# A change to a kernel

A Trainium2 kernel in raw Bass. Each change is traced through the code before it is run; then its result is given, and at the end why.

## The inputs

From the reference program:

~~~python
D_MODEL = 1024
BATCH = 1
SEQ = 256
DEPTH = 2
DEC_BATCH = 1
DEC_SEQ = 64
PAST_LEN = 256
CHUNK = 64
D_PLE = 256
N_ATT = (DEPTH + 1) // 2
N_REC = DEPTH // 2
HEAD_DIM = 64
FOX_HEADS = 8
Q_BLOCK = 128
SWA_HEADS = 8
SWA_KV_HEADS = 2
SWA_GROUP = SWA_HEADS // SWA_KV_HEADS
WINDOW = 128
WINDOW_CHUNKS = WINDOW // CHUNK
ML_HEADS = 4
ML_QK = 128
ML_V = 256
D_FF = 4096
CONV_W = 3
EPS = 1e-6
NEG = -1e30
ATT_SIZES = (FOX_HEADS * HEAD_DIM, FOX_HEADS * HEAD_DIM, FOX_HEADS * HEAD_DIM, FOX_HEADS, SWA_HEADS * HEAD_DIM, SWA_KV_HEADS * HEAD_DIM, SWA_KV_HEADS * HEAD_DIM)
REC_SIZES = (ML_HEADS * ML_QK, ML_HEADS * ML_QK, ML_HEADS * ML_V, ML_HEADS, ML_HEADS, ML_HEADS * ML_V)
ATT_IN = 3 * FOX_HEADS * HEAD_DIM + FOX_HEADS + SWA_HEADS * HEAD_DIM + 2 * SWA_KV_HEADS * HEAD_DIM
REC_IN = 2 * ML_HEADS * ML_QK + 2 * ML_HEADS * ML_V + 2 * ML_HEADS
ATT_OUT = (FOX_HEADS + SWA_HEADS) * HEAD_DIM
REC_OUT = ML_HEADS * ML_V
~~~

The reference program's inputs, by name, type and shape:

~~~text
x_prompt: float32 [1, 256, 1024]
x_sample: float32 [1, 64, 1024]
p_prompt: float32 [2, 1, 256, 256]
p_sample: float32 [2, 1, 64, 256]
cache_fox_k: float32 [1, 1, 256, 8, 64]
cache_fox_v: float32 [1, 1, 256, 8, 64]
cache_fox_logf: float32 [1, 1, 256, 8]
cache_swa_k: float32 [1, 1, 128, 2, 64]
cache_swa_v: float32 [1, 1, 128, 2, 64]
state_mlstm_c: float32 [1, 1, 4, 128, 256]
state_mlstm_n: float32 [1, 1, 4, 128]
state_mlstm_m: float32 [1, 1, 4]
state_ffn_conv: float32 [2, 1, 2, 4096]
ln_mix_pre: float32 [2, 1024]
ln_mix_post: float32 [2, 1024]
ln_ffn_pre: float32 [2, 1024]
ln_ffn_post: float32 [2, 1024]
w_att_in: float32 [1, 1024, 2312]
fox_fb: float32 [1, 8]
swa_sink: float32 [1, 8]
w_att_out: float32 [1, 1024, 1024]
w_rec_in: float32 [1, 1024, 3080]
rec_ig_b: float32 [1, 4]
rec_fg_b: float32 [1, 4]
rec_norm: float32 [1, 1024]
w_rec_out: float32 [1, 1024, 1024]
w_ffn_up: float32 [2, 1024, 8192]
ffn_conv_w: float32 [2, 3, 4096]
ffn_conv_b: float32 [2, 4096]
w_ffn_down: float32 [2, 4096, 1024]
w_ple: float32 [2, 256, 1024]
w_ple_gate: float32 [2, 1024, 1024]
~~~

## The kernel

This version passes the check below. Parts that the changes do not touch are left out, as marked.

~~~python
from contextlib import ExitStack
import concourse.bass as bass
from concourse import mybir
ACT = mybir.ActivationFunctionType
ALU = mybir.AluOpType
F32 = mybir.dt.float32
F32R = mybir.dt.float32r
X = mybir.AxisListType.X
P = 128
D = 1024
KT = D // P
TP, TS = 256, 64
T = TP + TS
# ... lines 14 to 18 left out
MH, DK, DV = 4, 128, 256
EPS = 1e-6
# ... lines 21 to 26 stand in the diff
REC_COLS = [{"q": 0, "k": 512, "v": 1024, "og": 2056}[kind] + P * j for kind, j in REC_UNITS]
REC_AT = {unit: i for i, unit in enumerate(REC_UNITS)}
UNITS, at = {}, 0
# ... lines 30 to 103 left out
    banks, turn, last, previous = [], [0, 0], {}, []
# ... lines 105 to 112 left out
        last[b] = n
# ... lines 114 to 122 left out
def encoder_step(nc, I, O):
    ctx = ExitStack()
    with ctx:
# ... lines 126 to 128 left out
        def sem(name):
            if name not in made:
                made[name] = ctx.enter_context(nc.semaphore(name))
            return made[name]
# ... lines 133 to 142 left out
        def scratch(name, shape, dt=F32):
            n = 4
            for s in shape[1:]:
                n *= s
            a = cursor[0]
            cursor[0] += (n + 31) // 32 * 32
            assert cursor[0] <= scr1, (name, cursor[0] - scr1)
            return nc_at(name, shape, dt, offset=a)
        xtok = scratch("xtok", [P, 3, D])
        petok = scratch("petok", [P, 2, 3, 256])
# ... lines 153 to 159 left out
        S_sb = scratch("S_sb", [P, 2, 1088])
        kcdup = scratch("kcdup", [P, 2, P])
        PTs = scratch("PTs", [P, 384])
# ... lines 163 to 172 left out
        Stok = scratch("Stok", [P, 3, 256])
# ... lines 174 to 176 left out
        Vtok = scratch("Vtok", [P, 3, 512])
        Ktok = scratch("Ktok", [P, 3, 512])
# ... lines 179 to 197 left out
        Vaug = scratch("Vaug", [P, MH, 3, DV + 1])
        Kg = scratch("Kg", [P, MH, 3, P])
        Dm = scratch("Dm", [P, MH, 448])
        Pm = scratch("Pm", [P, 2, 448])
        MT = scratch("MT", [P, 448])
# ... lines 203 to 211 stand in the diff
        yf = {n: scratch("y_" + n, [P, 2, 3]) for n in ("den", "r", "ss", "v", "w", "f")}
        Cp = nc_at("Cp", [P, MH, DV + 1], F32, offset=base + FT * T * 4 + 24 * T * 4)
        xT = sb("xT", [P, KT, T])
        hH = sb("hH", [P, KT, T], F32R)
        hL = sb("hL", [P, KT, T], F32R)
        mix = sb("mix", [P, KT, T])
        sqb = sb("sqb", [P, KT, T])
# ... lines 219 to 232 left out
        PC = sb("PC", [P, 2, P])
# ... lines 234 to 241 left out
        ident = sb("ident", [P, P])
# ... lines 243 to 256 left out
        def gid(name, i=0):
            return GROUPS[name, i]
        def gbank(g):
            return bank[BANKS[g]]
        def done(g):
            return bank_done[BANKS[g]]
        READ = {}
        def read_by(name, signal, n, earlier=0):
# ... lines 265 to 295 left out
        for gi in range(len(GROUPS)):
# ... lines 297 to 303 left out
        def bank_full(eng, g, it=0):
# ... lines 305 to 313 left out
                eng.wait_ge(sem("sq"), 8 * NORMS[stage] + j + 1)
                if n:
                    eng.wait_ge(sem("sq_added"), added(stage, n))
                ops.tensor_tensor(sqb[:, base, :], sqb[:, base, :], sqb[:, j, :], ALU.add).then_inc(sem("sq_added"), 1)
# ... lines 318 to 322 left out
        def _(sp):
# ... lines 324 to 333 left out
            for l in range(2):
# ... lines 335 to 340 left out
                with sp.Fori(0, FT // 2) as it:
                    for s in range(4):
# ... lines 343 to 346 left out
                        dst = raw[:, u % R, :].rearrange("p (k c) -> p k c", k=KT)
                        sp.dma_start(dst, src).then_inc(raw_landed[u % R], 16)
                u0 = UNITS[f"down{l}"]
                with sp.Fori(0, KT) as it:
                    for s in range(4):
                        u = u0 + s
                        sp.wait_ge(lo_ready, it * 4 + (u - R + 1))
                        src = I["w_ffn_down"][l][s * D:(s + 1) * D, bass.ds(it * P, P)].rearrange("(k p) c -> p k c", p=P)
                        dst = raw[:, u % R, :].rearrange("p (k c) -> p k c", k=KT)
# ... lines 356 to 360 left out
            for half in range(2):
                c = y_columns(half)
                for t in range(3):
                    sp.wait_ge(sem("ytok"), 3 * half + t + 1)
                    dst = O["y_prompt"][0, t * P:t * P + P] if t < 2 else O["y_sample"][0]
# ... lines 366 to 372 left out
        def _(pool):
            g = nc.gpsimd
            ch = sem("const_step")
# ... lines 376 to 414 left out
            pool.dma_start(sinkb[:], I["swa_sink"][0:1, :].to_broadcast([P, NH])).then_inc(ld_band, 16)
            for l in range(2):
                pool.dma_start(petok[:, l, 0:2, :], I["p_prompt"][l, 0].rearrange("(t p) d -> p t d", p=P)).then_inc(ld_pe, 16)
                pool.dma_start(petok[0:TS, l, 2, :], I["p_sample"][l, 0]).then_inc(ld_pe, 16)
            for i, nm in enumerate(("w_att_in", "w_rec_in")):
                c = (1536, 2048)[i]
                pool.dma_start(wnr[:, i], I[nm][0][:, c:c + 8].rearrange("(k p) c -> p k c", p=P)).then_inc(sem("ld_narrow"), 16)
# ... lines 422 to 427 stand in the diff
            pool.dma_start(bcol[0:4, 2:3], I["rec_fg_b"].rearrange("a h -> h a"), allow_slow_non_contiguous=True).then_inc(sem("ld_bias"), 16)
# ... lines 429 to 432 left out
            for i, nm in enumerate(("ln_mix_pre", "ln_mix_post", "ln_ffn_pre", "ln_ffn_post")):
# ... lines 434 to 439 left out
            def store(dst, src, short_rows=False):
                pool.dma_start(dst, src, allow_slow_non_contiguous=short_rows).then_inc(st, 16)
                n_st[0] += 1
            for l in range(2):
                if l == 0:
                    def spread_queries(s):
# ... lines 446 to 448 left out
                        g.tensor_copy(QB[64:128, s, 64:128], mix[64:128, tile, TP:T]).then_inc(sem("queries"), 1)
                    pool.wait_ge(sem("in_read0"), 1)
                    for group in range(2):
                        for half in range(2):
                            g.tensor_copy(kdup[64 * half:64 * half + 64, group, :], kplain[64 * group:64 * group + 64, :]).then_inc(sem("keys_doubled"), 1)
# ... lines 454 to 456 left out
                    store(O["s_swa_k"][0, 0, 0:64].rearrange("p h d -> p (h d)"), kcs[64:128, :])
                    store(O["s_swa_v"][0, 0, 0:64].rearrange("p h d -> p (h d)"), vcs[64:128, :])
                    pool.wait_ge(sem("lf_tok"), 1)
                    store(O["p_fox_logf"][0, 0].rearrange("(t p) h -> p t h", p=P), lftok[:, 0:2, :])
                    store(O["s_fox_logf"][0, 0], lftok[0:TS, 2, :])
                    for s in range(5, 8):
# ... lines 463 to 471 stand in the diff
                    g.memset(wide[:].bitcast(F32), 0.0)
                    g.memset(selM[:].bitcast(F32), 0.0).then_inc(sem("M_zero"), 1)
                    pool.dma_start(C[:, :, 0:DV], I["state_mlstm_c"][0, 0].rearrange("h k v -> k h v")).then_inc(sem("ld_state"), 16)
                    pool.dma_start(C[:, :, DV:DV + 1], I["state_mlstm_n"][0, 0].rearrange("h (k a) -> k h a", a=1),
                                   allow_slow_non_contiguous=True).then_inc(sem("ld_state"), 16)
                    pool.dma_start(m0[:], I["state_mlstm_m"][0].to_broadcast([P, MH])).then_inc(sem("ld_state"), 16)
# ... lines 478 to 490 stand in the diff
                        if e[0] == "W":
# ... lines 492 to 494 left out
                            g.tensor_tensor(mix[:, h, TP:T], mix[:, h, TP:T], sdec[:, h, :], ALU.mult).then_inc(sem("q_scaled"), 1)
                        elif e[0] == "Y":
                            h = e[1]
                            pool.wait_ge(sem("Yvar"), h + 1)
                            g.tensor_tensor(yf["w"][:, h % 2, :], yf["v"][:, h % 2, :], cst[:, 2:5], ALU.pow).then_inc(sem("Yroot"), 1)
                    pool.wait_ge(sem("C_new"), MH)
# ... lines 501 to 509 left out
                inverse_rms(f"ffnpre{l}")
# ... lines 511 to 519 stand in the diff
                    store(O["p_ml_n"][0, 0].rearrange("h (k a) -> k h a", a=1), Cp[:, :, DV:DV + 1], True)
                def ffn_round(it):
                    for s in range(2):
                        pool.wait_ge(sem(f"gelu{l}"), it * 2 + (s + 1))
                        pool.wait_ge(sem(f"us{l}"), it * 2 + (s + 1))
                        g.tensor_tensor(fb[:, s, 0:TP], cv[:, s, 0:TP], us[:, s, 0:TP], ALU.mult)
                        g.tensor_tensor(fb[:, s, TP:T], cv[:, s, TP + 2:T + 2], us[:, s, TP:T], ALU.mult)
                        tail = gp[:, s, 192:324].rearrange("p (b r) -> p b r", b=2)[:, :, 64:66]
                        dst = cs[:, :, bass.ds(it * 2 + s, 1)].rearrange("p (b r) j -> p b (r j)", b=2)
                        g.tensor_copy(dst, tail).then_inc(sem(f"f{l}"), 1)
# ... lines 530 to 541 left out
        def _(pe):
            mmul = nc.tensor.matmul
            trans = nc.tensor.transpose
# ... lines 545 to 562 left out
                        pe.wait_ge(sem("sq"), 8 * NORMS[summed] + k - 1)
# ... lines 564 to 582 left out
            def stats(stage):
                base = ADDED[stage][0] - 1
                pe.wait_ge(sem("sq_added"), added(stage, len(ADDED[stage])))
                tile_sums(base, base == 0)
                pe.wait_ge(sem("sq"), 8 * NORMS[stage] + KT)
                tile_sums(KT - 1, False, True)
            def spread_rms(stage):
                for t, (t0, n) in enumerate(TOK):
                    pe.wait_ge(sem("diag"), 3 * NORMS[stage] + t + 1)
                    m = mmul(bank[5][:, t0:t0 + n], ones[:], diag[:, t, P - n:P], start=True, stop=True)
                m.then_inc(sem("rms_rows"), 1)
# ... lines 594 to 604 stand in the diff
                gi = gid("par", i)
                bank_free(pe, gi)
                trans(gbank(gi)[:, 0:n], rows[0:n, l, :], ident[0:n, 0:n]).then_inc(done(gi), 1)
            for i in range(WARM):
                mmul(bank[7][:, 0:P], ones[:], ident[:], start=True, stop=True)
            pe.wait_ge(sem("ld_x"), 48)
# ... lines 611 to 617 stand in the diff
                if j >= 3:
                    for i in range(3):
                        mmul(bank[7][:, 0:P], ones[:], ident[:], start=True, stop=True)
            def narrow(l):
# ... lines 622 to 627 left out
                weights = wide if l else wide0
# ... lines 629 to 648 left out
            def input_attention():
# ... lines 650 to 653 left out
                for name, i in attention_events():
# ... lines 655 to 662 left out
                    elif name == "pe":
                        if i == 0:
# ... lines 665 to 671 stand in the diff
                        narrow(0)
# ... lines 673 to 688 left out
            def turn_cache(j):
# ... lines 690 to 697 left out
                m.then_inc(done(gi), 1)
            def turn_forget():
# ... lines 700 to 704 left out
                for t in range(2):
                    m = trans(gbank(gi)[0:8, 64 + t * P:64 + (t + 1) * P], clf[:, t, :], ident[:])
                m.then_inc(done(gi), 1)
            def turn_tok(name, i):
                gi = gid(name, i)
# ... lines 710 to 717 stand in the diff
                if s:
# ... lines 719 to 734 left out
                if fox:
                    for t in range(2):
                        for half in range(2):
                            hf, h = 64 * half, 2 * p + half
# ... lines 739 to 742 left out
                for t in range(2):
                    for half in range(2):
                        hf = 64 * half
# ... lines 746 to 751 left out
                mmul(bank[6][:, w:w + TS], QB[:, s, :], k[:, TP:T], start=False, stop=True, skip_group_check=True).then_inc(sem("s_done"), 1)
            def turn_weights(s):
                b = s % 2
                for half in range(2):
                    gi = gid(("pt_e", "pt_o")[half], s)
                    bank_free(pe, gi)
                    pe.wait_ge(sem("p_ready"), 5 * s + 2 * half + 2)
                    for i, c in enumerate((0, P, 2 * P)):
                        m = trans(gbank(gi)[:, i * P:(i + 1) * P], S_sb[:, b, 384 * half + c:384 * half + c + P], ident[:])
                    m.then_inc(done(gi), 1)
                gi = gid("pt_s", s)
                bank_free(pe, gi)
                pe.wait_ge(sem("p_ready"), 5 * s + 5)
# ... lines 765 to 771 stand in the diff
                bank_free(pe, gi)
# ... lines 773 to 775 left out
                c = [(2 * p + half) * 64 if fox else P + (p // 2) * 64 for half in range(2)]
                V = Vtok if fox else Stok
                for t in range(2):
                    for half in range(2):
                        hf, W = 64 * half, (PTe, PTo)[half]
# ... lines 781 to 796 stand in the diff
                bank_free(pe, gi)
                pe.wait_ge(sem("Kg"), MH)
                pe.wait_ge(sem("vtok_read"), 8)
                for t in range(2):
                    m = mmul(gbank(gi)[:, 0:DV + 1], Kg[:, h, t, :], Vaug[:, h, t, :], start=t == 0, stop=t == 1)
                m.then_inc(done(gi), 1)
            def input_recurrent():
                for e in recurrent_events():
# ... lines 805 to 816 left out
                    elif name == "rows":
# ... lines 818 to 825 stand in the diff
                        gi = gid("spread", h)
# ... lines 827 to 833 stand in the diff
                        bank_free(pe, gi)
                        pe.wait_ge(sem("in_read1"), REC_AT["k", h] + 1)
# ... lines 836 to 849 stand in the diff
                        pe.wait_ge(sem("in_read1"), REC_AT["v", 2 * h + 1] + 1)
                        for i, tiles in enumerate(((0, 1), (2,))):
# ... lines 852 to 860 stand in the diff
                        b = h % 2
                        pe.wait_ge(sem("vtok_read"), 2 * h + 2)
                        pe.wait_ge(sem("M_init"), 1)
# ... lines 864 to 870 stand in the diff
                            if t == 2:
# ... lines 872 to 892 stand in the diff
                else:
# ... lines 894 to 901 left out
                if l == 1:
                    prompt_state(0)
                    pe.wait_ge(sem("C_new"), MH)
# ... lines 905 to 984 left out
        def _(act):
            A = nc.scalar.activation
# ... lines 987 to 989 left out
            def hi(u, it=None):
# ... lines 991 to 999 left out
                A(wh[:, u % R, :], raw[:, u % R, :], ACT.Copy).then_inc(hi_ready, 1)
            def prenorm(l, j, col):
                A(hH[:, j, :], xT[:, j, :], ACT.Copy, scale=NC[:, l, col + j:col + j + 1]).then_inc(sem("h_hi"), 1)
                A(sqb[:, j, :], xT[:, j, :], ACT.Square).then_inc(sem("sq"), 1)
            def tok_copy(name, i):
                gi = gid(name, i)
                b = gbank(gi)
# ... lines 1007 to 1014 stand in the diff
                    act.wait_ge(sem("s_moved"), 5 * s + i + 1)
                    A(S_sb[:, b, c:c + w], S_sb[:, b, c:c + w], ACT.Exp, scale=-1.0, bias=nmax[:, b, i:i + 1],
                      accum_out=aden[:, b, i:i + 1]).then_inc(sem("s_exp"), 1)
                if s < 4:
                    act.wait_ge(sem("sink_in"), s + 1)
                    A(es[:, b, :], dm[:, b, :], ACT.Exp).then_inc(sem("sink_exp"), 1)
            def pt_copy(s):
                gi = gid("pt_e", s)
                bank_full(act, gi)
                if s:
                    act.wait_ge(done(gid("o", s - 1)), s)
                A(PTe[:], gbank(gi)[:, 0:384], ACT.Copy).then_inc(sem("pt_e"), 1)
                gi = gid("pt_s", s)
# ... lines 1028 to 1034 stand in the diff
                A(OH[:, K_ORDER[s], :], gbank(gi)[:, 0:T], ACT.Copy).then_inc(sem("o_hi0"), 1)
            def input_attention():
                for j in range(KT):
                    act.wait_ge(sem("x_in"), j + 1)
                    if j == 0:
                        act.wait_ge(sem("par_in"), 1)
                    A(hH[:, j, :], xT[:, j, :], ACT.Copy, scale=NC[:, 0, 64 + j:65 + j]).then_inc(sem("h_hi"), 1)
# ... lines 1042 to 1044 left out
                for j in range(KT):
                    A(sqb[:, j, :], xT[:, j, :], ACT.Square).then_inc(sem("sq"), 1)
# ... lines 1047 to 1052 left out
                for r0 in range(0, P, 32):
                    ins = A(selR[r0:r0 + 8, :], ident[0:8, 0:8], ACT.Copy)
# ... lines 1055 to 1086 left out
            def input_recurrent():
                u0 = UNITS["in1"]
                act.wait_ge(sem("M_zero"), 1)
                for i, (part, c) in enumerate(((wnH, 0), (wnH, 4), (wnL, 0), (wnL, 4))):
                    ins = A(wide[:, :, 32 * i:32 * i + 4], part[:, :, c:c + 4].bitcast(F32), ACT.Copy)
# ... lines 1092 to 1094 left out
                for e in recurrent_events():
                    name, a = e[0], e[1:]
                    if name == "unit":
                        i = a[0]
                        hi(u0 + i + R)
                        if i == 3:
                            act.wait_ge(sem("lf_abs"), 2)
                            A(zl, zl, ACT.Exp, scale=-1.0).then_inc(sem("lf_exp"), 1)
                            act.wait_ge(sem("lf_exp"), 2)
                            A(zl, zl, ACT.Ln, bias=cst[0:4, 1:2]).then_inc(sem("lf_ln"), 1)
                        elif i == 4:
                            act.wait_ge(sem("mu_ready"), 1)
                            A(NM[0:4, :], mu, ACT.Copy, scale=-1.0).then_inc(sem("mu_hi"), 1)
# ... lines 1108 to 1110 left out
                            A(sig[:, j, :], sig[:, j, :], ACT.Sigmoid).then_inc(sem("og"), 1)
# ... lines 1112 to 1118 stand in the diff
                        for part, dst in ((32, zf), (96, zl), (64, zi)):
                            ins = A(dst, gbank(gi)[part:part + 4, 0:T], ACT.Copy)
                        ins.then_inc(sem("z_parts"), 1)
                    elif name == "spread":
# ... lines 1123 to 1125 left out
                        act.wait_ge(sem("rows_read"), 1)
# ... lines 1127 to 1134 stand in the diff
                        gi = gid("ktok", h)
# ... lines 1136 to 1143 stand in the diff
                        gi = gid("vtok", 2 * h)
                        bank_full(act, gi)
# ... lines 1146 to 1161 stand in the diff
                            act.wait_ge(sem("mo_f"), j + 1)
                            A(OH[:, j, :], obuf[:, v, :], ACT.Copy).then_inc(sem("o_hi1"), 1)
            hi(0)
            for l in range(2):
# ... lines 1166 to 1169 left out
                for i in range(8):
                    gi = gid(f"out{l}", i)
                    bank_full(act, gi)
                    A(sqb[:, i, :], gbank(gi)[:, 0:T], ACT.Square).then_inc(sem("sq"), 1)
                    A(mix[:, i, :], gbank(gi)[:, 0:T], ACT.Copy, scale=NC[:, l, 72 + i:73 + i]).then_inc(sem("mixed"), 1)
# ... lines 1175 to 1193 left out
                def ffn_round(it, first=False):
# ... lines 1195 to 1198 left out
                    for s in range(2):
# ... lines 1200 to 1203 left out
                        A(cv[:, s, :], gp[:, s, 2:T + 4], ACT.Identity, scale=PC[:, l, bass.ds(j + 64, 1)],
                          bias=PC[:, l, bass.ds(j + 96, 1)]).then_inc(sem(f"cv{l}"), 1)
# ... lines 1206 to 1220 left out
                            A(sqb[:, i, :], gbank(gi)[:, 0:T], ACT.Square).then_inc(sem("sq"), 1)
# ... lines 1222 to 1263 left out
        def _(dve):
# ... lines 1265 to 1305 left out
            def scaled(l, i, dst, rows=slice(0, P), factor=None, src_rows=None, last=True, name=None):
                sr = src_rows or rows
                src = gbank(gid(name or f"in{l}", i))[sr, 0:T]
                if factor is None:
                    ins = V.tensor_tensor(dst, src, rstd[sr, :], ALU.mult)
                else:
                    ins = V.scalar_tensor_tensor(out=dst, in0=src, scalar=factor, in1=rstd[sr, :], op0=ALU.mult, op1=ALU.mult)
# ... lines 1313 to 1341 left out
            def scores_moved(s):
# ... lines 1343 to 1349 left out
                for i, (bk, c0, c, w) in enumerate(pieces(s)):
                    if i % 2 == 0:
                        dve.wait_ge(sem("s_done"), 3 * s + i // 2 + 1)
                    V.tensor_tensor_reduce(out=S_sb[:, b, c:c + w], in0=bank[bk][:, c0:c0 + w], in1=masks[i], scale=-1.0,
                                           scalar=3e38 if fox else nsink5[:, s, i:i + 1], op0=ALU.add, op1=ALU.min,
                                           accum_out=nmax[:, b, i:i + 1]).then_inc(sem("s_moved"), 1)
# ... lines 1356 to 1358 left out
            def normalise(s):
# ... lines 1360 to 1367 left out
                for i, (_, _, c, w) in enumerate(pieces(s)):
                    V.tensor_scalar(S_sb[:, b, c:c + w], S_sb[:, b, c:c + w], ainv[:, b, i:i + 1], None, ALU.mult).then_inc(sem("p_ready"), 1)
            def pt_copy(s):
                gi = gid("pt_o", s)
                bank_full(dve, gi)
                if s:
                    dve.wait_ge(done(gid("o", s - 1)), s)
                V.tensor_copy(PTo[:], gbank(gi)[:, 0:384]).then_inc(sem("pt_o"), 1)
            def o_lo(s):
# ... lines 1377 to 1382 stand in the diff
                    n = (P, 96 + 8 * (i // 2))[i % 2]
                    V.tensor_copy((PC, NC)[i % 2][:, i // 2, 0:n], gbank(gid("par", i))[:, 0:n]).then_inc(sem("par_in"), 1)
                def x_in(j):
                    gi = gid("x", j)
                    bank_full(dve, gi)
                    V.tensor_copy(xT[:, j, :], gbank(gi)[:, 0:T]).then_inc(sem("x_in"), 1)
# ... lines 1389 to 1455 left out
            def cache_in(j):
# ... lines 1457 to 1465 left out
                for half in range(2):
                    src = sinkb[:].rearrange("p (a b) -> p a b", b=2)[:, :, half:half + 1]
                    rows = slice(64 * half, 64 * half + 64)
                    V.tensor_copy(sink5[:, :, 2 * half:2 * half + 1], src)
                    V.tensor_copy(sink5[:, :, 2 * half + 1:2 * half + 2], src)
                    ins = V.tensor_copy(sink5[rows, :, 4:5], src[rows])
# ... lines 1472 to 1503 left out
            def running_rows():
# ... lines 1505 to 1514 left out
                dve.wait_ge(sem("M_init"), 1)
                V.scalar_tensor_tensor(out=G[0:4, :], in0=zi, scalar=bcol[0:4, 1:2], in1=Brow, op0=ALU.add, op1=ALU.subtract).then_inc(step, 1)
                dve.wait_ge(step, 4)
                for c, n, first in ((0, TP, 0.0), (TP, TS, bcol[0:4, 3:4])):
                    ins = V.tensor_tensor_scan(out=mu[:, c:c + n], data0=one.to_broadcast([4, n]), data1=G[0:4, c:c + n], initial=first,
# ... lines 1520 to 1523 left out
            def input_recurrent():
                st = sem("y_step")
                ns = [0]
                def link(ins):
                    ns[0] += 1
                    ins.then_inc(st, 1)
                    dve.wait_ge(st, ns[0])
                u0 = UNITS["in1"]
                def in1_read(i):
                    bank_full(dve, gid("in1", i))
                    kind, j = REC_UNITS[i]
                    if kind == "k":
                        scaled(1, i, mix[:, 4 + j, :], factor=DK ** -0.5)
                    else:
                        scaled(1, i, {"q": mix, "v": sqb, "og": sig}[kind][:, j, :])
                def head_norm(h):
                    b = h % 2
# ... lines 1541 to 1554 stand in the diff
                    link(V.tensor_tensor(v, v, r, ALU.mult))
                    V.tensor_scalar(v, v, EPS, None, ALU.add).then_inc(sem("Yvar"), 1)
                def head_scale(h):
                    b = h % 2
                    r, f = yf["r"][:, b, :], yf["f"][:, b, :]
# ... lines 1560 to 1567 stand in the diff
                        i = a[0]
                        if i == 2:
# ... lines 1570 to 1579 left out
                        if i == 4:
                            dve.wait_ge(sem("mu_hi"), 1)
                            V.scalar_tensor_tensor(out=NM[32:36, :], in0=mu, scalar=-1.0, in1=NM[0:4, :].bitcast(F32),
                                                   op0=ALU.mult, op1=ALU.subtract).then_inc(sem("mu_split"), 1)
# ... lines 1584 to 1586 left out
                    elif name == "narrow":
                        gate_rows()
# ... lines 1589 to 1597 stand in the diff
                        bank_full(dve, gi)
                        V.tensor_tensor(Dm[:, h, 0:TP], gbank(gi)[:, 0:TP], MT[:, 0:TP], ALU.add)
                        V.tensor_tensor(Dm[:, h, TP:448], gbank(gi)[:, P:T], MT[:, TP:448], ALU.add).then_inc(sem("D_raw"), 1)
                    elif name == "W":
# ... lines 1602 to 1604 left out
                        if h >= 2:
# ... lines 1606 to 1612 stand in the diff
                        head_scale(a[0])
                    elif name == "Cs":
# ... lines 1615 to 1617 left out
                        V.scalar_tensor_tensor(out=C[:, h, :], in0=C[:, h, :], scalar=sdec[:, h, TS - 1:TS], in1=gbank(gi)[:, 0:DV + 1],
                                               op0=ALU.mult, op1=ALU.add).then_inc(sem("C_new"), 1)
# ... lines 1620 to 1718 left out
    arrays, ins = {}, {}
# ... lines 1720 to 1722 left out
        ins[name] = nc.dram_tensor(f"in_{name}", a.shape, F32, kind="ExternalInput").ap()
# ... lines 1724 to 1727 left out
~~~

## The check

Each version is built for the chip and then run in the instruction-level simulator with its race detector on. The run must end, and the outputs must be finite and agree with the reference within bounds. A version can fail by a data race, a semaphore race, a deadlock, NaN or inf, wrong values, a read of memory that it has not written, or a refusal by the build. The simulator fills memory that was never written with NaN and refuses most reads of bytes that still belong to an earlier tile. The race detector takes semaphore waits and drains, with what follows from them, as order. Queue order serves between TensorE's matmuls and transposes, except in the row-tile case below; on another engine it does not order a compute instruction's write after an earlier compute instruction's read, whatever the distance. It also counts as data races, when nothing orders them, two engines on one PSUM bank and 32-partition quadrant, reads included; two matmuls from different row tiles of one tiling mode into one bank and quadrant; and two Pool instructions in which different Q7 cores both read or both write the same 16 partitions, the cores being counted from each operand's start partition. A wait on an engine's compute instruction covers its earlier compute instructions. Most reads of SBUF or PSUM bytes last written under another tensor's name are refused, padding included.

## Change 1, to the kernel above

~~~diff
--- before.py
+++ after.py
@@ -21,6 +21,7 @@
 NEG = -1e30
 R = 4
 TOK = [(0, 128), (128, 128), (256, 64)]
+TURNED = [(slice(0, P), slice(0, P)), (slice(P, TP), slice(0, P)), (slice(T - P, T), slice(TS, P))]
 ATT_COLS = [2056, 2184] + [1544 + P * p for p in range(4)] + [512 * j + P * p for p in range(4) for j in range(3)]
 REC_UNITS = ([("q", h) for h in range(4)] + [("k", h) for h in range(4)] + [("v", j) for j in range(4)] + [("og", 0), ("og", 1), ("v", 4), ("v", 5)]
              + [("og", 2), ("og", 3), ("v", 6), ("v", 7)] + [("og", j) for j in range(4, 8)])
@@ -203,9 +204,9 @@
         C = scratch("C", [P, MH, DV + 1])
         Y = scratch("Y", [P, 2, 3, DV])
         wide = scratch("wide", [P, KT, 100], F32R)
-        NM = scratch("NM", [36, T], F32R)
-        selM = scratch("selM", [36, MH], F32R)
-        G = scratch("G", [36, T])
+        NM = scratch("NM", [P, T], F32R)
+        selM = scratch("selM", [P, MH], F32R)
+        G = scratch("G", [P, T])
         tokG = scratch("tokG", [P, 3, 36])
         sdec = scratch("sdec", [P, MH, TS])
         m0 = scratch("m0", [P, MH])
@@ -422,6 +423,8 @@
             pool.dma_start(prow[0:96, 0, :], I["ffn_conv_w"][0].rearrange("t (j c) -> (t j) c", c=P)).then_inc(par0, 16)
             pool.dma_start(prow[96:128, 0, :], I["ffn_conv_b"][0].rearrange("(j c) -> j c", c=P)).then_inc(par0, 16)
             inverse_rms("mixpre0")
+            pool.wait_ge(sem("x_in"), KT)
+            g.memset(PTs[0:TS, P:3 * P], 0.0).then_inc(sem("PT_zero"), 1)
             pool.dma_start(kcache[:], I["cache_fox_k"][0, 0].rearrange("(t p) h d -> p t (h d)", p=P)).then_inc(ld_cache, 16)
             pool.dma_start(bcol[:, 0:1], I["fox_fb"].rearrange("a h -> h a"), allow_slow_non_contiguous=True).then_inc(sem("ld_bias"), 16)
             pool.dma_start(bcol[0:4, 1:2], I["rec_ig_b"].rearrange("a h -> h a"), allow_slow_non_contiguous=True).then_inc(sem("ld_bias"), 16)
@@ -463,9 +466,9 @@
                         spread_queries(s)
                     pool.wait_ge(sem("vt_read"), 5)
                     store(O["p_fox_v"][0, 0].rearrange("(t p) h d -> p t (h d)", p=P), Vtok[:, 0:2, :])
-                    store(O["s_fox_v"][0, 0].rearrange("p h d -> p (h d)"), Vtok[0:TS, 2, :])
+                    store(O["s_fox_v"][0, 0].rearrange("p h d -> p (h d)"), Vtok[TS:P, 2, :])
                     store(O["p_swa_v"][0, 0].rearrange("p h d -> p (h d)"), Stok[:, 1, P:2 * P])
-                    store(O["s_swa_v"][0, 0, 64:128].rearrange("p h d -> p (h d)"), Stok[0:TS, 2, P:2 * P])
+                    store(O["s_swa_v"][0, 0, 64:128].rearrange("p h d -> p (h d)"), Stok[TS:P, 2, P:2 * P])
                 else:
                     signal, value = FULL[gid("down0", 7)]
                     pool.wait_ge(signal, value)
@@ -478,13 +481,18 @@
                     g.memset(NM[:].bitcast(F32), 0.0)
                     g.memset(G[:], 0.0)
                     g.memset(Vaug[:, :, :, DV:DV + 1], 1.0)
+                    g.memset(Vaug[0:TS, :, 2, 0:DV], 0.0)
+                    g.memset(Pm[0:TS, :, 384:448], 0.0)
+                    g.memset(Kg[0:TS, :, 2, :], 0.0)
+                    g.memset(Y[0:TS, :, 2, :], 0.0)
+                    g.memset(tokG[0:TS, 2, :], 0.0)
                     g.memset(yf["ss"][:], 1.0)
                     g.memset(yf["den"][:], 1.0)
                     link(g.memset(MT[:], 0.0))
                     for c in (0, 256):
                         link(g.affine_select(out=MT[:, c:c + P], in_=MT[:, c:c + P], compare_op=ALU.is_ge, fill=NEG, base=0,
                                              pattern=[[1, P]], channel_multiplier=-1))
-                    g.tensor_copy(MT[0:64, 384:448], MT[0:64, 0:64]).then_inc(sem("M_init"), 1)
+                    g.tensor_copy(MT[TS:P, 384:448], MT[TS:P, TS:P]).then_inc(sem("M_init"), 1)
                     add_squares(pool, g, "mixpre1")
                     inverse_rms("mixpre1")
                     for e in recurrent_events():
@@ -511,9 +519,9 @@
                 if l == 0:
                     pool.wait_ge(sem("kt_read"), 5)
                     store(O["p_fox_k"][0, 0].rearrange("(t p) h d -> p t (h d)", p=P), Ktok[:, 0:2, :])
-                    store(O["s_fox_k"][0, 0].rearrange("p h d -> p (h d)"), Ktok[0:TS, 2, :])
+                    store(O["s_fox_k"][0, 0].rearrange("p h d -> p (h d)"), Ktok[TS:P, 2, :])
                     store(O["p_swa_k"][0, 0].rearrange("p h d -> p (h d)"), Stok[:, 1, 0:P])
-                    store(O["s_swa_k"][0, 0, 64:128].rearrange("p h d -> p (h d)"), Stok[0:TS, 2, 0:P])
+                    store(O["s_swa_k"][0, 0, 64:128].rearrange("p h d -> p (h d)"), Stok[TS:P, 2, 0:P])
                 else:
                     pool.wait_ge(sem("Cp"), MH)
                     store(O["p_ml_c"][0, 0].rearrange("h k v -> k h v"), Cp[:, :, 0:DV])
@@ -594,11 +602,12 @@
             def rms_at(stage, at):
                 return lambda k: spread_rms(stage) if k == at else None
             def turn_rows(gi, n_rows, src, col):
-                for t, (t0, n) in enumerate(TOK):
-                    m = trans(gbank(gi)[:, t0:t0 + n], src(t, n)[:, col * P:(col + 1) * P], ident[0:n, 0:n])
+                for t in range(3):
+                    m = trans(gbank(gi)[:, t * P:(t + 1) * P], src(t)[:, col * P:(col + 1) * P], ident[:])
                 m.then_inc(done(gi), 1)
             pe.wait_ge(sem("const"), 1)
             pe.wait_ge(sem("const_step"), 3)
+            pe.wait_ge(sem("pads"), 2)
             def parameters(i):
                 l, rows = i // 2, (prow, nrow)[i % 2]
                 n = (P, 96 + 8 * l)[i % 2]
@@ -611,7 +620,7 @@
             for j in range(KT):
                 gi = gid("x", j)
                 bank_free(pe, gi)
-                turn_rows(gi, T, lambda t, n: xtok[0:n, t, :], j)
+                turn_rows(gi, T, lambda t: xtok[:, t, :], j)
                 if j == 1:
                     pe.wait_ge(sem("ld_norms0"), 16 * 5)
                     parameters(1)
@@ -665,7 +674,7 @@
                             pe.wait_ge(sem("ld_pe"), 64)
                         gi = gid("pe", i)
                         bank_free(pe, gi)
-                        turn_rows(gi, T, lambda t, n: petok[0:n, i // 2, t, :], i % 2)
+                        turn_rows(gi, T, lambda t: petok[:, i // 2, t, :], i % 2)
                     elif name == "cache":
                         turn_cache(i)
                     elif name == "narrow":
@@ -710,8 +719,8 @@
                 bank_free(pe, gi)
                 src = (sqb[:, 4, :] if i == 0 else sqb[:, i - 1, :]) if name == "vt" else (kplain[:] if i == 0 else kT[:, i - 1, :])
                 pe.wait_ge(sem("in_read0"), (2 if i == 0 else 9 + 3 * (i - 1)) if name == "vt" else (1 if i == 0 else 8 + 3 * (i - 1)))
-                for t, (t0, n) in enumerate(TOK):
-                    m = trans(gbank(gi)[0:n, t * P:(t + 1) * P], src[:, t0:t0 + n], ident[:])
+                for t, (tokens, _) in enumerate(TURNED):
+                    m = trans(gbank(gi)[:, t * P:(t + 1) * P], src[:, tokens], ident[:])
                 m.then_inc(done(gi), 1)
             def scores(s):
                 fox, p = s > 3, s % 4
@@ -765,7 +774,7 @@
                 n = 2 if s > 3 else 1
                 for i in range(n):
                     trans(gbank(gi)[:, i * P:(i + 1) * P], S_sb[:, b, 768 + i * P:768 + (i + 1) * P], ident[:])
-                trans(gbank(gi)[0:64, n * P:(n + 1) * P], S_sb[:, b, 768 + n * P:768 + n * P + 64], ident[:]).then_inc(done(gi), 1)
+                trans(gbank(gi)[:, n * P:(n + 1) * P], S_sb[:, b, 768 + n * P - 64:768 + n * P + 64], ident[:]).then_inc(done(gi), 1)
             def values(s):
                 fox, p = s > 3, s % 4
                 gi = gid("o", s)
@@ -781,16 +790,17 @@
                         mmul(gbank(gi)[hf:hf + 64, t * P:TP], V[:, t, c[half]:c[half] + 64], W[:, 2 * t * P:2 * t * P + (2 - t) * P],
                              start=t == 0, stop=t == 1)
                 pe.wait_ge(sem("pt_s"), s + 1)
+                if s == 0:
+                    pe.wait_ge(sem("PT_zero"), 1)
                 n = 2 if fox else 1
                 for i in range(n + 1):
                     for half in range(2):
                         hf = 64 * half
                         if i == n:
-                            v, w = V[0:64, 2, c[half]:c[half] + 64], PTs[0:64, n * P + hf:n * P + hf + 64]
+                            v = V[:, 2, c[half]:c[half] + 64]
                         else:
                             v = vcache[:, i, c[half]:c[half] + 64] if fox else vcs[:, c[half] - P:c[half] - P + 64]
-                            w = PTs[:, i * P + hf:i * P + hf + 64]
-                        m = mmul(gbank(gi)[hf:hf + 64, TP:T], v, w, start=i == 0, stop=i == n)
+                        m = mmul(gbank(gi)[hf:hf + 64, TP:T], v, PTs[:, i * P + hf:i * P + hf + 64], start=i == 0, stop=i == n)
                 m.then_inc(done(gi), 1)
             def prompt_state(h):
                 gi = gid("Cp", h)
@@ -818,8 +828,8 @@
                         gi = gid("rows")
                         bank_free(pe, gi)
                         pe.wait_ge(sem("rows_ready"), 1)
-                        for t, (t0, n) in enumerate(TOK):
-                            m = trans(gbank(gi)[0:n, t * 36:(t + 1) * 36], G[:, t0:t0 + n], ident[0:36, 0:36])
+                        for t, (tokens, _) in enumerate(TURNED):
+                            m = trans(gbank(gi)[:, t * P:(t + 1) * P], G[:, tokens], ident[:])
                         m.then_inc(done(gi), 1)
                     elif name == "spread":
                         h = a[0]
@@ -827,7 +837,7 @@
                         bank_free(pe, gi)
                         pe.wait_ge(sem("mu_split"), 1)
                         pe.wait_ge(sem("sel_M"), 1)
-                        mmul(gbank(gi)[:, 0:T], selM[:, h:h + 1].to_broadcast([36, P]), NM[:], start=True, stop=True).then_inc(done(gi), 1)
+                        mmul(gbank(gi)[:, 0:T], selM[:, h:h + 1].to_broadcast([P, P]), NM[:], start=True, stop=True).then_inc(done(gi), 1)
                     elif name == "W":
                         h = a[0]
                         gi = gid("W", h)
@@ -836,14 +846,14 @@
                         b, q, k = gbank(gi), mix[:, h, :], mix[:, 4 + h, :]
                         mmul(b[:, 0:TP], k[:, 0:P], q[:, 0:TP], start=True, stop=True)
                         mmul(b[:, TP:TP + P], k[:, P:TP], q[:, P:TP], start=True, stop=True)
-                        mmul(b[0:TS, 384:448], k[:, TP:T], q[:, TP:T], start=True, stop=True).then_inc(done(gi), 1)
+                        mmul(b[:, 384:448], k[:, T - P:T], q[:, TP:T], start=True, stop=True).then_inc(done(gi), 1)
                     elif name == "ktok":
                         h = a[0]
                         gi = gid("ktok", h)
                         bank_free(pe, gi)
                         pe.wait_ge(sem("in_read1"), REC_AT["k", h] + 1)
-                        for t, (t0, n) in enumerate(TOK):
-                            m = trans(gbank(gi)[0:n, t * P:(t + 1) * P], mix[:, 4 + h, t0:t0 + n], ident[:])
+                        for t, (tokens, _) in enumerate(TURNED):
+                            m = trans(gbank(gi)[:, t * P:(t + 1) * P], mix[:, 4 + h, tokens], ident[:])
                         m.then_inc(done(gi), 1)
                     elif name == "vtok":
                         h = a[0]
@@ -852,9 +862,8 @@
                             gi = gid("vtok", 2 * h + i)
                             bank_free(pe, gi)
                             for c, t in enumerate(tiles):
-                                t0, n = TOK[t]
                                 for v in range(2):
-                                    m = trans(gbank(gi)[0:n, c * DV + v * P:c * DV + (v + 1) * P], sqb[:, 2 * h + v, t0:t0 + n], ident[:])
+                                    m = trans(gbank(gi)[:, c * DV + v * P:c * DV + (v + 1) * P], sqb[:, 2 * h + v, TURNED[t][0]], ident[:])
                             m.then_inc(done(gi), 1)
                     elif name == "Y":
                         h = a[0]
@@ -864,7 +873,7 @@
                         pe.wait_ge(sem("P"), h + 1)
                         terms = [[(Pm[:, b, 0:P], Vaug[:, h, 0, :])],
                                  [(Pm[:, b, P:TP], Vaug[:, h, 0, :]), (Pm[:, b, TP:TP + P], Vaug[:, h, 1, :])],
-                                 [(Pm[0:TS, b, 384:448], Vaug[0:TS, h, 2, :]), (mix[:, h, TP:T], C[:, h, :])]]
+                                 [(Pm[:, b, 448 - P:448], Vaug[:, h, 2, :]), (mix[:, h, T - P:T], C[:, h, :])]]
                         for t in range(3):
                             gi = gid("Y", 3 * h + t)
                             bank_free(pe, gi)
@@ -872,21 +881,23 @@
                                 pe.wait_ge(sem("q_scaled"), h + 1)
                                 pe.wait_ge(sem("ld_state"), 48)
                             for i, (weights, values) in enumerate(terms[t]):
-                                m = mmul(gbank(gi)[0:TOK[t][1], 0:DV + 1], weights, values, start=i == 0, stop=i == len(terms[t]) - 1)
+                                m = mmul(gbank(gi)[:, 0:DV + 1], weights, values, start=i == 0, stop=i == len(terms[t]) - 1)
                             m.then_inc(done(gi), 1)
                     elif name == "Cs":
                         h = a[0]
                         gi = gid("Cs", h)
                         bank_free(pe, gi)
                         pe.wait_ge(sem("Kg"), h + 1)
-                        mmul(gbank(gi)[:, 0:DV + 1], Kg[0:TS, h, 2, :], Vaug[0:TS, h, 2, :], start=True, stop=True).then_inc(done(gi), 1)
+                        mmul(gbank(gi)[:, 0:DV + 1], Kg[:, h, 2, :], Vaug[:, h, 2, :], start=True, stop=True).then_inc(done(gi), 1)
                     elif name == "heads":
                         h = a[0]
                         pe.wait_ge(sem("Yn"), 3 * h + 3)
                         for v in range(2):
                             gi = gid("heads", 2 * h + v)
                             bank_free(pe, gi)
-                            turn_rows(gi, T, lambda t, n: Y[0:n, h % 2, t, :], v)
+                            for t in (0, 2, 1):
+                                m = trans(gbank(gi)[:, TURNED[t][0]], Y[:, h % 2, t, v * P:(v + 1) * P], ident[:])
+                            m.then_inc(done(gi), 1)
             for l in range(2):
                 if l == 0:
                     input_attention()
@@ -1007,8 +1018,7 @@
                 bank_full(act, gi)
                 dst, c = (Stok, P if name == "vt" else 0) if i == 0 else ((Vtok if name == "vt" else Ktok), (i - 1) * P)
                 t = 1 if (name, i) == ("kt", 0) else 0
-                A(dst[:, t:2, c:c + P], b[:, t * P:TP].rearrange("p (t c) -> p t c", c=P), ACT.Copy)
-                A(dst[0:TS, 2, c:c + P], b[0:TS, TP:TP + P], ACT.Copy).then_inc(sem(f"{name}_read"), 1)
+                A(dst[:, t:3, c:c + P], b[:, t * P:3 * P].rearrange("p (t c) -> p t c", c=P), ACT.Copy).then_inc(sem(f"{name}_read"), 1)
             def weights(s):
                 b = s % 2
                 for i, (_, _, c, w) in enumerate(pieces(s)):
@@ -1028,7 +1038,7 @@
                 bank_full(act, gi)
                 n = 2 if s > 3 else 1
                 A(PTs[:, 0:n * P], gbank(gi)[:, 0:n * P], ACT.Copy)
-                A(PTs[0:64, n * P:(n + 1) * P], gbank(gi)[0:64, n * P:(n + 1) * P], ACT.Copy).then_inc(sem("pt_s"), 1)
+                A(PTs[TS:P, n * P:(n + 1) * P], gbank(gi)[TS:P, n * P:(n + 1) * P], ACT.Copy).then_inc(sem("pt_s"), 1)
             def o_hi(s):
                 gi = gid("o", s)
                 bank_full(act, gi)
@@ -1112,7 +1122,7 @@
                     elif name == "rows":
                         act.wait_ge(sem("rows_read"), 1)
                         A(tokG[:, 0:2, 32:36], tokG[:, 0:2, 32:36], ACT.Exp, scale=-1.0)
-                        A(tokG[0:TS, 2, 32:36], tokG[0:TS, 2, 32:36], ACT.Exp, scale=-1.0).then_inc(sem("m_scales"), 1)
+                        A(tokG[TS:P, 2, 32:36], tokG[TS:P, 2, 32:36], ACT.Exp, scale=-1.0).then_inc(sem("m_scales"), 1)
                     elif name == "narrow":
                         gi = gid("narrow1", 0)
                         bank_full(act, gi)
@@ -1127,8 +1137,8 @@
                         act.wait_ge(sem("ld_state"), 48)
                         A(sdec[:, h, :], gbank(gi)[:, TP:T], ACT.Exp, bias=m0[:, h:h + 1]).then_inc(sem("sdec"), 1)
                         for t, (c, w) in enumerate(((0, TP), (TP, P), (384, TS))):
-                            n = TOK[t][1]
-                            ins = A(Dm[0:n, h, c:c + w], Dm[0:n, h, c:c + w], ACT.Exp, bias=tokG[0:n, t, h:h + 1])
+                            rows = TURNED[t][1]
+                            ins = A(Dm[rows, h, c:c + w], Dm[rows, h, c:c + w], ACT.Exp, bias=tokG[rows, t, h:h + 1])
                         ins.then_inc(sem("D"), 1)
                     elif name == "ktok":
                         h = a[0]
@@ -1136,8 +1146,8 @@
                         bank_full(act, gi)
                         act.wait_ge(sem("D"), h + 1)
                         for t, last in enumerate((TP - 1, 383, 447)):
-                            n = TOK[t][1]
-                            ins = A(Kg[0:n, h, t, :], gbank(gi)[0:n, t * P:(t + 1) * P], ACT.Copy, scale=Dm[0:n, h, last:last + 1])
+                            rows = TURNED[t][1]
+                            ins = A(Kg[rows, h, t, :], gbank(gi)[rows, t * P:(t + 1) * P], ACT.Copy, scale=Dm[rows, h, last:last + 1])
                         ins.then_inc(sem("Kg"), 1)
                     elif name == "vtok":
                         h = a[0]
@@ -1146,16 +1156,16 @@
                         A(Vaug[:, h, 0:2, 0:DV], gbank(gi)[:, :].rearrange("p (t c) -> p t c", t=2), ACT.Copy).then_inc(sem("vtok_read"), 1)
                         gi = gid("vtok", 2 * h + 1)
                         bank_full(act, gi)
-                        A(Vaug[0:TS, h, 2, 0:DV], gbank(gi)[0:TS, 0:DV], ACT.Copy).then_inc(sem("vtok_read"), 1)
+                        A(Vaug[TS:P, h, 2, 0:DV], gbank(gi)[TS:P, 0:DV], ACT.Copy).then_inc(sem("vtok_read"), 1)
                     elif name == "Y":
                         h = a[0]
                         if h >= 2:
                             bank_full(act, gid("heads", 2 * (h - 2) + 1))
                         for t in range(3):
-                            n = TOK[t][1]
+                            rows = TURNED[t][1]
                             gi = gid("Y", 3 * h + t)
                             bank_full(act, gi)
-                            A(Y[0:n, h % 2, t, :], gbank(gi)[0:n, 0:DV], ACT.Square, accum_out=yf["ss"][0:n, h % 2, t:t + 1]).then_inc(sem("Yss"), 1)
+                            A(Y[rows, h % 2, t, :], gbank(gi)[rows, 0:DV], ACT.Square, accum_out=yf["ss"][rows, h % 2, t:t + 1]).then_inc(sem("Yss"), 1)
                     elif name == "heads":
                         for v in range(2):
                             j = 2 * a[0] + v
@@ -1377,6 +1387,8 @@
                 dve.wait_ge(sem("o_hi0"), s + 1)
                 j = K_ORDER[s]
                 V.tensor_tensor(OL[:, j, :], gbank(gid("o", s))[:, 0:T], OH[:, j, :].bitcast(F32), ALU.subtract).then_inc(sem("o_lo0"), 1)
+            V.memset(xtok[TS:P, 2, :], 0.0).then_inc(sem("pads"), 1)
+            V.memset(petok[TS:P, :, 2, :], 0.0).then_inc(sem("pads"), 1)
             def input_attention():
                 def par_in(i):
                     bank_full(dve, gid("par", i))
@@ -1541,14 +1553,14 @@
                     den, r, v, ss = (yf[nm][:, b, :] for nm in ("den", "r", "v", "ss"))
                     dve.wait_ge(sem("m_scales"), 1)
                     for t in range(3):
-                        n = TOK[t][1]
+                        rows = TURNED[t][1]
                         gi = gid("Y", 3 * h + t)
                         dve.wait_ge(sem("Yss"), 3 * h + t + 1)
-                        ins = V.tensor_scalar(den[0:n, t:t + 1], gbank(gi)[0:n, DV:DV + 1], -1.0, tokG[0:n, t, 32 + h:33 + h], ALU.mult, ALU.max)
+                        ins = V.tensor_scalar(den[rows, t:t + 1], gbank(gi)[rows, DV:DV + 1], -1.0, tokG[rows, t, 32 + h:33 + h], ALU.mult, ALU.max)
                     link(ins)
                     for t in range(3):
-                        n = TOK[t][1]
-                        ins = V.tensor_tensor(den[0:n, t:t + 1], gbank(gid("Y", 3 * h + t))[0:n, DV:DV + 1], den[0:n, t:t + 1], ALU.max)
+                        rows = TURNED[t][1]
+                        ins = V.tensor_tensor(den[rows, t:t + 1], gbank(gid("Y", 3 * h + t))[rows, DV:DV + 1], den[rows, t:t + 1], ALU.max)
                     link(ins)
                     link(V.reciprocal(r, den))
                     link(V.scalar_tensor_tensor(out=v, in0=ss, scalar=1.0 / DV, in1=r, op0=ALU.mult, op1=ALU.mult))
@@ -1560,8 +1572,8 @@
                     dve.wait_ge(sem("Yroot"), h + 1)
                     link(V.tensor_tensor(f, yf["w"][:, b, :], r, ALU.mult))
                     for t in range(3):
-                        n = TOK[t][1]
-                        V.tensor_scalar(Y[0:n, b, t, :], gbank(gid("Y", 3 * h + t))[0:n, 0:DV], f[0:n, t:t + 1], None, ALU.mult).then_inc(sem("Yn"), 1)
+                        rows = TURNED[t][1]
+                        V.tensor_scalar(Y[rows, b, t, :], gbank(gid("Y", 3 * h + t))[rows, 0:DV], f[rows, t:t + 1], None, ALU.mult).then_inc(sem("Yn"), 1)
                 for e in recurrent_events():
                     name, a = e[0], e[1:]
                     if name == "unit":
@@ -1589,9 +1601,9 @@
                     elif name == "rows":
                         gi = gid("rows")
                         bank_full(dve, gi)
-                        src = gbank(gi)[:, 0:108].rearrange("p (t c) -> p t c", t=3)
+                        src = gbank(gi)[:, 0:3 * P].rearrange("p (t c) -> p t c", t=3)[:, :, 0:36]
                         V.tensor_copy(tokG[:, 0:2, :], src[:, 0:2, :])
-                        V.tensor_copy(tokG[0:TS, 2, :], src[0:TS, 2, :]).then_inc(sem("rows_read"), 1)
+                        V.tensor_copy(tokG[TS:P, 2, :], src[TS:P, 2, :]).then_inc(sem("rows_read"), 1)
                     elif name == "spread":
                         h = a[0]
                         gi = gid("spread", h)
@@ -1606,7 +1618,7 @@
                             bank_full(dve, gid("Y", 3 * (h - 2) + 2))
                         bank_full(dve, gi)
                         V.tensor_tensor(Pm[:, h % 2, 0:384], gbank(gi)[:, 0:384], Dm[:, h, 0:384], ALU.mult)
-                        V.tensor_tensor(Pm[0:TS, h % 2, 384:448], gbank(gi)[0:TS, 384:448], Dm[0:TS, h, 384:448], ALU.mult).then_inc(sem("P"), 1)
+                        V.tensor_tensor(Pm[TS:P, h % 2, 384:448], gbank(gi)[TS:P, 384:448], Dm[TS:P, h, 384:448], ALU.mult).then_inc(sem("P"), 1)
                     elif name == "Y":
                         head_norm(a[0])
                     elif name == "scale":
~~~

### Trace

1. The hunks, in order.
- `TURNED`: token slices 0:128, 128:256, 192:320; row slices 0:128, 0:128, 64:128.
- `NM`, `selM`, `G` grow from 36 to 128 partitions.
- Pool: waits `x_in` ≥ 8, zeroes `PTs[0:64, 128:384]`, increments `PT_zero`.
- Sample V and K stores read rows 64:128.
- Pool, layer 1: five new memsets on rows 0:64 (`Vaug`, `Pm`, `Kg`, `Y`, `tokG`); the `MT` copy moves to rows 64:128.
- PE: `turn_rows` becomes full 128×128, bank columns 0:384; waits `pads` ≥ 2.
- PE: `turn_tok`, `turn_weights`, `values`, rows, spread, W, ktok, vtok, Y, Cs, heads use 128 rows; `values(0)` waits `PT_zero`.
- ACT and DVE readers move to rows 64:128; `tok_copy` becomes one instruction.
- DVE: memsets of `xtok[64:128, 2]` and `petok[64:128, :, 2]`, each incrementing `pads`.

2. Space. `scratch` counts `shape[1:]` only, so the three reshaped tensors take the same bytes per partition. Widest new PSUM outputs are 384 fp32 columns (rows, x), inside a 512-column bank.

3. `turn_rows`. Tile 2 lands in columns 256:384; tokens 256..319 sit in 256:320 and zeros in 320:384. `x_in` reads `0:T`. The pads are written on partitions 64:128, disjoint from `petok[0:TS, l, 2, :]` loaded by DMA, and `pe.wait_ge(sem("pads"), 2)` orders them before the first transpose. Both increments come from DVE, so value 2 has one meaning. `ident[:]` is covered by the `const` waits above it.

4. `PTs` memset. `x_in` ≥ 8 holds the memset until `xtok` is consumed, and `petok` is allocated between `xtok` and `PTs`; the cursor resets are left out. Is the memset ordered against ACT's `A(PTs[:, 0:n * P], ...)`? For s = 0, n = 1: ACT writes columns 0:128 on all rows and rows 64:128 of 128:256, neither overlapping the memset. PE reads after `PT_zero`. For s = 4, n = 2: ACT overwrites columns 128:256 on all rows, after `done(gid("o", s - 1))` in `pt_copy`, which follows PE's `PT_zero` wait. For s = 4..7 the last block is 256:384, whose rows 0:64 stay zero. With s ascending, blocks 128:256 are used as zero only for s < 4; the event order is left out.

5. `values`, i == n. Bank row r of the last transpose is `S_sb` column 768+nP−64+r, so rows 64:128 hold the 64 new keys. `V[:, 2, ...]` rows 0:64 hold tokens 192..255 from the merged `tok_copy`, finite, multiplied by zeros. The extra columns read, 832:896 (n = 1) and 960:1024 (n = 2), lie inside the block the preceding transpose already reads under `p_ready` ≥ 5s+5. The stores of `Vtok`, `Stok`, `Ktok` rows 64:128 match tokens 256..319.

6. New layer-1 memsets. They precede `link(g.memset(MT[:], 0.0))`; a wait on that instruction covers earlier Pool ones, and `M_init` follows. Do two adjacent memsets put different cores on the same partitions? All start at partition 0, so core k serves the same 16 partitions in each; `Vaug` column 256 and columns 0:256 are also disjoint. ACT and DVE write only rows 64:128 of those tile-2 regions. PE's Y event waits `M_init`. `Cs` waits `Kg` ≥ h+1, which follows `D`, `rows_read`, `rows_ready` and `running_rows`' `dve.wait_ge(sem("M_init"), 1)`. Whether `Y` or `Pm` alias a still-live tensor depends on left-out cursor lines; `MT`, zeroed at the same point, is `Pm`'s allocation neighbour.

7. `MT` copy. `MT[64:128, 64:128]` is the mask for key p−64 against query c−64, correct for rows 64:128 of 384:448. Both operands start at partition 64, while the `affine_select` writer started at 0; the writer is `link`ed, so the read is ordered. DVE then reads `MT[:, TP:448]`, whose rows 0:64 of 384:448 remain 0.0 from the memset, finite.

8. Spread. `selM[:]` and `NM[:]` are memset whole, so rows 36:128 contribute 0×0. `G[:]` likewise; tile 2 transposes tokens 192..319 into columns 256:384, and `src[TS:P, 2, 0:36]` picks the sample tokens.

9. W. `k[:, 192:320]` gives bank rows 64:128 as sample keys, matching `Dm[TS:P]` and `tokG[TS:P, 2]`. Three `start=True` matmuls in one bank do not accumulate. k was complete under `in_read1`.

10. Y, t = 2, values. `Pm[:, b, 320:448]`: columns 320:384 are prompt weights, written on all rows by DVE under `P`; rows 0:64 meet zero `Vaug` columns 0:256 but 1.0 in column 256. For output rows 64:128 the weights are `Pm[0:64, 384:448]` = 0, so the denominator column is unharmed. Output rows 0:64 are finite and unread. `mix[:, h, 192:320]` puts scaled sample queries on rows 64:128. `Cs`: `Kg[0:64]` = 0 removes the ones.

11. Does the wider `mix[:, h, 192:256]` read race? Pool's `q_scaled` writes only `TP:T`. The later writer is `mix[:, i, :]` at `out1`, which follows PE's Y matmuls through `Yn` and the bank counters, and those already covered columns 256:320 of the same instruction.

12. `yf` rows. `ss` and `den` rows 0:64 of column 2 keep 1.0 at first; `reciprocal(r, den)` and `pow` run on all rows with finite values. `accum_out` on rows 64:128 meets the same initial 1.0 that rows 0:64 met before, and tiles 0 and 1 show it is not added.

13. Heads. Order t = 0, 2, 1: columns 0:128, 192:320, 128:256. Tile 2 writes zeros to 192:256 and sample heads to 256:320; tile 1 then overwrites 128:256. The Trainium skill, "PSUM — Partial Sum Buffer", states that matmuls start and complete in program order. Does the fp32 transpose of tile 1 add onto tile 2's written bits? The flag `trans` sets is not printed; if it added, it would add onto the zeros of `Y[0:64, :, 2]`, and 128:192 is fresh in either case once an earlier transpose cleared the bank. All are full-array tiles, so no row-tile conflict arises. `Y[0:64, :, 2]` is never rewritten, as ACT and DVE use `rows` 64:128.

14. PSUM engine pairs. ACT and DVE readers moved to quadrants 2–3 together and keep their `Yss` ordering. Wider PE writes stay within each group's bank behind `bank_free`. DVE operands in `Pm`, `den` all start at partition 64, the same quadrant.

15. Weighing. No printed line yields a certain fault. The riskiest new access is the early `PTs` memset, which could overlap `petok` or another live scratch tensor; `pool.wait_ge(sem("x_in"), KT)` and the `PT_zero` wait close what the printed lines show. Next come the layer-1 memsets, closed by `M_init`. The forecast is a pass, with a race or a stale-name read as the residual risk.

Verdict before the run: it passes the check (chance of passing: 66 in 100).

### Result

The version failed with a data race.

~~~text
RaceCondition: Serialization hazard (Pool instruction with Q7 core 0 reading SBUF partitions 64-79 then Pool instruction with Q7 core 4 reading SBUF partitions 64-79): the earlier instruction is Pool instruction #225 and engine Pool is only synchronized with Pool instructions through #224 when the current instruction issues; two Q7 cores both reading, or both writing, the same 16 SBUF partitions at the same time can corrupt data and hang the Pool engine (seen on trn2 hardware). Make the Pool engine wait for the earlier instruction's completion before it issues the current one.
Earlier instruction:
I-724 :  PL TensorCopy wait:S[const_step]>=22 out=[dt.float32@MT_95_set+29056:[[448, 64], [1, 64]]] in=[dt.float32@MT_95_set+28736:[[448, 64], [1, 64]]]  update:S[M_init]++1
Current instruction:
I-726 :  PL TensorTensor wait:S[sq]>=34 out=[dt.float32@sqb_set:[[2560, 128], [1, 320]]] in=[dt.float32@sqb_set:[[2560, 128], [1, 320]], dt.float32@sqb_set+320:[[2560, 128], [1, 320]]] op=AluOpType.add  update:S[sq_added]++1
~~~

## Trying a fix

The message names two Pool instructions. I-724 is `g.tensor_copy(MT[TS:P, 384:448], MT[TS:P, TS:P])`: its offset 28736 is 64*448 + 64. Pool cores are counted from the operand's start partition, so core 0 reads partitions 64-79. I-726, likely the first addition of `add_squares(pool, g, "mixpre1")`, reads `sqb` from partition 0, so core 4 reads 64-79. Its wait on `sq` does not cover the copy, which is Pool instruction #225, while Pool is synchronized only through #224. The change set this off by moving the copy from rows 0:64 to `TS:P`. The rows are needed for the sample layout, so this repair keeps them and makes Pool wait for the copy's completion. `M_init`, its own increment, supplies that once before all later Pool work. The new Pool memsets start at partition 0.

~~~diff
--- before.py
+++ after.py
@@ -494,4 +494,5 @@
                                              pattern=[[1, P]], channel_multiplier=-1))
                     g.tensor_copy(MT[TS:P, 384:448], MT[TS:P, TS:P]).then_inc(sem("M_init"), 1)
+                    pool.wait_ge(sem("M_init"), 1)
                     add_squares(pool, g, "mixpre1")
                     inverse_rms("mixpre1")
~~~

Pool now issues the first `sqb` addition only after the copy has completed, so cores 0 and 4 cannot both read partitions 64-79. The copy already increments `M_init` by 1 and waits only on Pool's own earlier steps, so no count changes and no cycle arises. The instructions before the copy are covered by the `const_step` wait of 22. The residual risk is a second fault later in layer 1, in the padded rows or the `heads` transposes, which this stop could have hidden. Chance of passing: 85 in 100.

The patched version passed the check.

The run confirms that Pool's wait on `M_init` cures the fault: the copy completes before the addition issues. It gives up only the overlap of that small copy with Pool's next work and keeps all of the change. The cause's "likely" for the addition rests on left-out lines of `add_squares`. No second fault showed in the simulator, and the patched version was not run on a chip.

## Why change 1 failed

The deciding rule comes from the check's statement: two Pool instructions in which different Q7 cores both read, or both write, the same 16 partitions race when nothing orders them. The message shows that the rule goes by partitions: the two reads are of different tensors. Before the change the copy read `MT[0:64, 0:64]`, so the copy and the addition gave the same cores the same partitions, and no wait was needed between them. PE and DVE wait on `M_init`; Pool did not.

The message says the hazard was seen on trn2. The Trainium skill, "GPSIMD Engine Reference", states that consecutive Pool instructions are no barrier between cores.

The trace in hindsight. Step 7 visited the faulty instruction and, on Pool, looked only backwards: "Both operands start at partition 64, while the `affine_select` writer started at 0; the writer is `link`ed, so the read is ordered." It noticed the start partition, yet considered only accesses to `MT` and did not look at the following Pool instruction. The printed code showed it: `add_squares(pool, g, "mixpre1")` stands directly after the copy with no Pool wait on `M_init`, and the printed addition spans all 128 partitions of `sqb`.

Step 6 applied the core rule, but to the memsets only. Step 15's "No printed line yields a certain fault" is therefore false, and it ranked the `PTs` memset as the main risk; the patched version keeps that memset unchanged and passes. The column and row counts of steps 3, 5, 10 and 13 hold on recount.

To carry over. When a change moves a Pool operand's start partition, compare its core-to-partition mapping, reads with reads and writes with writes, with every Pool instruction before and after it that no wait separates from it, whatever tensors they touch. Where different cores meet on the same 16 partitions, Pool must wait for the earlier instruction's completion before it issues the later one; where the cores agree or the partitions are disjoint, this rule asks for no wait.
